# A change to a kernel

A Trainium2 kernel in raw Bass. Each change is traced through the code before it is run; then its result is given, and at the end why.

## The inputs

From the reference program:

~~~python
D_MODEL = 1024
BATCH = 1
SEQ = 1024
DEPTH = 2
GRID_W = 64
CTX_LEN = 256
EPS = 1e-6
F_GROUPS = 4
F_GDIM = 64
F_WIDTH = F_GROUPS * F_GDIM
NA_HEADS = 8
HEAD_DIM = 64
NA_WIDTH = NA_HEADS * HEAD_DIM
NA_WIN_R = 8
NA_WIN_C = 16
ATTN_SCALE = HEAD_DIM ** -0.5
ROPE_BASE = 10000.0
ROPE_HALF = HEAD_DIM // 2
ROPE_PER_AXIS = HEAD_DIM // 4
CONV_WIDTH = 256
CONV_K = 3
N_BRANCH = 3
COL_F = 0
COL_Q = COL_F + F_WIDTH
COL_K = COL_Q + NA_WIDTH
COL_V = COL_K + NA_WIDTH
COL_CX = COL_V + NA_WIDTH
COL_CB = COL_CX + CONV_WIDTH
COL_CC = COL_CB + CONV_WIDTH
COL_G = COL_CC + CONV_WIDTH
IN_WIDTH = COL_G + N_BRANCH * D_MODEL
N_EXPERTS = 16
N_GROUPS = 4
EXPERTS_PER_GROUP = N_EXPERTS // N_GROUPS
TOPK_GROUPS = 1
TOP_K = 2
D_EXPERT = 512
MOE_BLOCK = 128
kernel_name = 'hybrid_fourier_na_conv_grouped_moe_dit'
_drawn_inputs = setup_inputs
def setup_inputs(seed: int = 0) -> dict:
    key = jax.random.key(seed)
    ks = jax.random.split(key, 24)
    D = D_MODEL
    def nrm(k, shape, scale):
        return jax.random.normal(k, shape, jnp.float32) * scale
    return {
        'x': nrm(ks[0], (BATCH, SEQ, D), 1.0),
        'c': nrm(ks[1], (BATCH, D), 1.0),
        'ctx': nrm(ks[2], (BATCH, CTX_LEN, D), 1.0),
        'c_ctx': nrm(ks[3], (D,), 1.0),
        'ada_w': nrm(ks[4], (DEPTH, D, 6 * D), 0.5 * D ** -0.5),
        'ada_b': nrm(ks[5], (DEPTH, 6 * D), 0.02),
        'norm1_g': 1.0 + nrm(ks[6], (DEPTH, D), 0.05),
        'w_in': nrm(ks[7], (DEPTH, D, IN_WIDTH), D ** -0.5),
        'qn_g': 1.0 + nrm(ks[8], (DEPTH, HEAD_DIM), 0.05),
        'kn_g': 1.0 + nrm(ks[9], (DEPTH, HEAD_DIM), 0.05),
        'rpb': nrm(ks[10], (DEPTH, NA_HEADS, 2 * NA_WIN_R - 1, 2 * NA_WIN_C - 1), 0.2),
        'conv_w': nrm(ks[11], (DEPTH, CONV_K, CONV_WIDTH), CONV_K ** -0.5),
        'w_f': nrm(ks[12], (DEPTH, F_WIDTH, D), F_WIDTH ** -0.5),
        'w_na': nrm(ks[13], (DEPTH, NA_WIDTH, D), NA_WIDTH ** -0.5),
        'w_cv': nrm(ks[14], (DEPTH, CONV_WIDTH, D), CONV_WIDTH ** -0.5),
        'w_o': nrm(ks[15], (DEPTH, D, D), D ** -0.5),
        'norm2_g': 1.0 + nrm(ks[16], (DEPTH, D), 0.05),
        'router_w': nrm(ks[17], (D, N_EXPERTS), D ** -0.5),
        'router_b': nrm(ks[18], (N_EXPERTS,), 0.01),
        'w1': nrm(ks[19], (DEPTH, N_EXPERTS, D, D_EXPERT), D ** -0.5),
        'w3': nrm(ks[20], (DEPTH, N_EXPERTS, D, D_EXPERT), D ** -0.5),
        'w2': nrm(ks[21], (DEPTH, N_EXPERTS, D_EXPERT, D), D_EXPERT ** -0.5),
    }
def setup_inputs(seed=0):
    import zlib
    import numpy as np
    out = dict(_drawn_inputs(seed))
    spreads = {}
    factors = {'qn_g': 5.909, 'kn_g': 5.512, 'rpb': 6.499}
    for name, (base, spread) in spreads.items():
        noise = np.random.default_rng([zlib.crc32(name.encode()), seed]).standard_normal(out[name].shape)
        drawn = base * np.exp(spread * noise) if base else spread * noise
        out[name] = __import__('jax').numpy.asarray(drawn.astype(out[name].dtype))
    for name, factor in factors.items():
        out[name] = (out[name] * factor).astype(out[name].dtype)
    return out
~~~

## The kernel

This version passes the check below. Parts that the changes do not touch are left out, as marked.

~~~python
import concourse.bass as bass
from concourse import mybir
from contextlib import ExitStack
import numpy as np
F32 = mybir.dt.float32
F32R = mybir.dt.float32r
I32 = mybir.dt.int32
ALU = mybir.AluOpType
ACT = mybir.ActivationFunctionType
AX = mybir.AxisListType
P = 128
D = 1024
DEPTH = 2
SEQ = 1024
CTX = 256
GRID_W = 64
ROWS = SEQ // GRID_W
EPS = 1e-6
KD = D // P
NTX = SEQ // P
NT = (SEQ + CTX) // P
TOK = SEQ + CTX
# ... lines 23 to 53 left out
C_SEL = C_DCTX + 4 * CTX
# ... lines 55 to 65 left out
A_QK = A_R + 12288
BIAS_SLOT = 2 * LOCAL + CTX
class Count:
    def __init__(self, sem, base=0):
        self.sem, self.base, self.n = sem, base, 0
    def up(self, instruction, by=1):
# ... lines 72 to 74 left out
    def now(self):
        return self.base + self.n
def hybrid_backbone(nc, a, out):
    with ExitStack() as es:
# ... lines 79 to 81 left out
        banks = [w[:, 512 * i:512 * i + 512] for w in wide for i in range(2)]
        banks += [es.enter_context(nc.psum_tensor(f"bank{i}", [P, 512], F32))[:] for i in range(4, 8)]
# ... lines 84 to 146 left out
        state["lasting_sem"] = pool_dma_sem
# ... lines 148 to 179 left out
def keep_turning(s, pe, bank, count):
    for _ in range(count):
        pe.matmul(bank[:, 0:P], s["ident"][:], s["ident"][:], start=True, stop=True)
def tiles_of(rows, k, t0, tn):
    return rows[:, t0 // P:(t0 + tn) // P, k, :]
def by_tile(bank):
    return bank.rearrange("p (t n) -> p t n", n=P)
# ... lines 187 to 221 left out
            dve.tensor_copy(self.rows[32 * j:32 * j + 2], self.s["banks"][6][32 * j:32 * j + 2, :])\
# ... lines 223 to 244 left out
def norm_columns(s, layer, v, w, h):
    src = (s["scale1"][:], s["mod"][:, layer, 0:KD, :], s["mod"][:, layer - 1, 5 * KD:6 * KD, :])[v]
    return [src[:, 4 * h + j, w:w + 1] for j in range(4)]
def w_rows_at():
    base = (6144, 14336, 6144, 8192), (12288, 18432, 10240, 22528)
    return [[A_ATT + at for at in part] for part in base]
def arrive_and_project(s, layer, last):
    nc, sem, place, part, vec, mod, banks = (s[k] for k in ("nc", "sem", "place", "part", "vec", "mod", "banks"))
# ... lines 253 to 288 left out
    work = first + second
    N1 = len(first)
    NF = sum(c == F for c, _ in first)
    place_of = {item: n for n, item in enumerate(work)}
# ... lines 293 to 298 left out
    def bank_of(n):
        c, t = work[n]
# ... lines 301 to 329 left out
    s_trig, s_tab, s_mm, s_free, s_vc = sem("trig_loaded"), sem("tables"), sem("row_product"), sem("f_rows"), \
        sem("v_rows")
    s_sq, s_ss, s_rt, s_ri, s_xr = sem("q_squared"), sem("q_sums"), sem("q_root"), sem("q_rinv"), sem("q_scaled")
    s_rot, s_sin, s_res = sem("q_rot"), sem("q_sin"), sem("qk_rows")
# ... lines 334 to 337 left out
    s_first = s["conv_first"] = s["lasting_sem"]("first_conv_product")
# ... lines 339 to 356 left out
    with nc.Block() as block:
        @block.sync
        def _(sp):
# ... lines 360 to 405 left out
            sp.wait_ge(s_mm, N1)
            load_weights(sp, K)
            for m, (c, t) in enumerate(second):
                if (c, t) == (K, 1):
                    sp.wait_ge(s_mm, N1 + m - 1)
# ... lines 411 to 422 left out
        def _(pe):
# ... lines 424 to 464 left out
            def first_values(k, tiles):
                for t in tiles:
                    mm = split_product(pe, banks[t][:], (HI[:, t, k, :], LO[:, t, k, :]),
                                       (whi[V][:, k], wlo[V][:, k]), k == 0, k == KD - 1)
                    if k == KD - 1:
                        mm.then_inc(s_mm, 1)
            def product_by_chunk(n, between=()):
                c, t = work[n]
# ... lines 473 to 489 left out
                mm.then_inc(s_mm, 1)
            def product(n):
                c, t = work[n]
                m = n - N1
                if m < 0:
                    bank = bank_of(n)
                    if n >= 4:
                        was = work[n - 4][0]
                        pe.wait_ge(s_free if was == F else s_vc, sum(k == was for k, _ in work[:n - 3]))
# ... lines 499 to 505 left out
                else:
                    bank = (4 + m) % 8
# ... lines 508 to 518 left out
                for k in range(KD):
# ... lines 520 to 522 left out
                    mm = split_product(pe, banks[bank][:, 0:width[c]], (HI[:, t, k, :], LO[:, t, k, :]),
                                       (whi[c][:, k], wlo[c][:, k]), k == 0, k == KD - 1)
                mm.then_inc(s_mm, 1)
            if layer == 0:
# ... lines 527 to 546 left out
                for n in range(4, N1):
                    product_by_chunk(n, turn_at.get(work[n], ()))
# ... lines 549 to 559 left out
            for n in range(N1, len(work)):
# ... lines 561 to 573 left out
        def _(act):
# ... lines 575 to 605 left out
            def copy_f(t):
                n = place_of[F, t]
                act.wait_ge(s_mm, n + 1)
                act.activation(U[:, t], banks[bank_of(n)][:, 0:256], ACT.Copy).then_inc(s_free, 1)
            def copy_v(t):
                n = place_of[V, t]
                act.wait_ge(s_mm, n + 1)
# ... lines 613 to 683 left out
            for m, (c, t) in enumerate(second):
# ... lines 685 to 691 left out
                act.wait_ge(s_mm, N1 + m + 1)
# ... lines 693 to 699 left out
        def _(dve):
# ... lines 701 to 751 left out
            def modulate_unit(u):
                dve.wait_ge(s_turn, u + 1)
                for j, (to, of) in enumerate(zip(columns_of(full[u % 2], u), columns_of(banks[5 + u % 2][:], u))):
                    dve.wait_ge(s_kept, chunk_of(u) + j + 1)
                    gain, shift = gain_and_shift(u, j)
                    dve.tensor_scalar(to, of, gain, shift, ALU.mult, ALU.add).then_inc(s_full, 1)
# ... lines 758 to 857 left out
        def _(pool):
# ... lines 859 to 861 left out
            for m, (c, t) in enumerate(second):
# ... lines 863 to 871 left out
                pool.tensor_tensor(o, xr[b].rearrange("p (h d) -> p h d", d=HD), gb, ALU.mult)\
                    .then_inc(s_sin, 1)
                pool.wait_ge(s_sin, m + 1)
# ... lines 875 to 880 left out
def conv_weights(s):
    return s["place"](A_R + 6 * KD * P, 2, KD, 3 * P)
def conv_parts(s):
    n = 3 * KD * P
    hi = [s["part"](A_R + at, KD, 3 * P) for at in (4 * n, 0)]
    lo = [s["part"](A_R + 2 * n + j * n, KD, 3 * P) for j in range(2)]
    return hi, lo
FOLD = NTX // 2
FOLD2 = FOLD // 2
SERIES = ((0, FOLD2, SEQ // 8), (FOLD2 * (SEQ // 8), FOLD2, SEQ // 8), (FOLD * (SEQ // 8), FOLD, SEQ // 4))
TABLE = FOLD * (SEQ // 8) + FOLD * (SEQ // 4)
def cosines(s):
    return s["place"](A_ATT, TABLE)
def sines(s):
    return s["place"](A_R + 3 * KD * P, TABLE)
def folded_rows(s):
    rows = s["place"](A_U, NT, F_WIDTH)
    sums = s["place"](A_R + 3 * KD * P + TABLE + FOLD2 * F_WIDTH, FOLD, F_WIDTH)
    return s["place"](A_R + 3 * KD * P + TABLE, FOLD2, F_WIDTH), sums, rows[:, FOLD:NTX]
def half_spectrum(s, pe, bank, ct, table):
    twice, sums, odd = folded_rows(s)
    for (at, tiles, n), rows, c0 in zip(SERIES, (twice, sums[:, FOLD2:FOLD], odd), (0, SEQ // 8, SEQ // 4)):
        for t in range(tiles):
            mm = pe.matmul(bank[:, c0:c0 + n], rows[:, t, ct * P:(ct + 1) * P], table[:, at + t * n:at + (t + 1) * n],
                           start=t == 0, stop=t == tiles - 1)
    return mm
def conv_branch(s, layer, last):
    nc, sem, place, vec, banks = s["nc"], s["sem"], s["place"], s["vec"], s["banks"]
    part = s["part"]
    HI, LO, YC = part(A_H, NT, KD, P), part(A_X, NT, KD, P), place(A_YC, 2, TOK)
    W = 3 * P
    wb = conv_weights(s)
# ... lines 913 to 918 stand in the diff
    u = place(at, UW)
    xc = [place(at + UW + i * 512, 512) for i in range(2)]
    y = place(A_R + 4 * KD * W + 4096, TOK)
    spans = [(0, 512, 1), (512, 512, 1)] + ([] if last else [(1024, 256, 3)])
    work = [(j, sp) for j in range(2) for sp in spans]
    ada_at = {}
    if layer == 0:
        ada = Modulations(s, FIRST_CHUNKS, CONV_CHUNKS, [place(A_ATT, KD, 512)],
                          place(A_ATT + 4096, 512))
        ada_at = {5: 0, 12: 1}
    segs = [(0, SEQ, 0)] + ([] if last else [(SEQ, CTX, SEQ + 2)])
    s_ahead, s_sine, s_fold = sem("cosines_loaded"), sem("sines_loaded"), sem("rows_folded")
    s_whi, s_wlo, s_mm, s_zero = sem("weights_hi"), sem("weights_lo"), sem("conv_product"), sem("conv_zeros")
    s_x, s_g, s_u, s_y = sem("conv_x"), sem("conv_gate"), sem("conv_u"), sem("conv_y")
    NW = len(spans)
    def load_cosines(sp):
        sp.dma_start(cosines(s), s["a"]["dft"][0]).then_inc(s_ahead, 16)
    def multiplied(eng, n, q):
        if n:
            eng.wait_ge(s_mm, 3 * n + q - 2)
        else:
            eng.wait_ge(s_first, q + 1)
    with nc.Block() as block:
        @block.sync
        def _(sp):
            s["clear_last"](sp)
            if layer == 0:
                for i in range(CONV_CHUNKS):
                    ada.load(sp, i)
            if layer:
                load_cosines(sp)
            sp.wait_ge(s_mm, 3 * NW - 3)
            sp.dma_start(sines(s), s["a"]["dft"][1]).then_inc(s_sine, 16)
            if layer == 0:
                sp.wait_ge(ada.product, CONV_CHUNKS)
                load_cosines(sp)
            sp.wait_ge(s_ahead, 16)
            sp.wait_ge(s_sine, 16)
        @block.tensor
        def _(pe):
            turn = None
            for n, (j, (t0, tn, _)) in enumerate(work):
                if n == 0:
                    continue
                if n >= 2:
                    pe.wait_ge(s_g, n - 1)
                    pe.wait_ge(s_u, n - 1)
                for q in range(3):
                    cols = slice(q * P, (q + 1) * P)
                    for k in range(KD):
                        if n == NW and q == 0:
                            pe.wait_ge(s_whi, k + 1)
                            pe.wait_ge(s_wlo, k + 1)
                        mm = split_product(pe, by_tile(banks[3 * (n % 2) + q][:, 0:tn]), (whi[j][:, k, cols], wlo[j][:, k, cols]),
                                           (tiles_of(HI, k, t0, tn), tiles_of(LO, k, t0, tn)), k == 0, k == KD - 1)
                    mm.then_inc(s_mm, 1)
                    if turn is not None:
                        ada.turn(pe, turn)
                        turn = None
                    if 3 * n + q in ada_at:
                        turn = ada_at[3 * n + q]
                        ada.multiply(pe, turn)
            if layer == 0:
                pe.wait_ge(ada.kept, CONV_CHUNKS)
            pe.wait_ge(s_ahead, 16)
# ... lines 984 to 989 stand in the diff
                act.activation(whi[1][:, k], wb[:, 1, k], ACT.Copy).then_inc(s_whi, 1)
            for n, (j, (t0, tn, _)) in enumerate(work):
                multiplied(act, n, 0)
                if n >= 2:
                    act.wait_ge(s_u, n - 1)
                act.activation(xc[n % 2][:, 0:tn], banks[3 * (n % 2)][:, 0:tn], ACT.Copy).then_inc(s_x, 1)
                multiplied(act, n, 1)
                act.activation(YC[:, j, t0:t0 + tn], banks[3 * (n % 2) + 1][:, 0:tn], ACT.Copy).then_inc(s_g, 1)
            act.wait_ge(s_g, len(work))
        @block.vector
        def _(dve):
            for k in range(KD):
                dve.wait_ge(s_whi, k + 1)
                dve.tensor_tensor(wlo[1][:, k], wb[:, 1, k], whi[1][:, k].bitcast(F32), ALU.subtract).then_inc(s_wlo, 1)
            dve.memset(u, 0.0).then_inc(s_zero, 1)
            twice, sums, odd = folded_rows(s)
            dve.tensor_tensor(sums, U[:, 0:FOLD], U[:, FOLD:NTX], ALU.add).then_inc(s_fold, 1)
            dve.wait_ge(s_fold, 1)
            dve.tensor_tensor(odd, U[:, 0:FOLD], U[:, FOLD:NTX], ALU.subtract).then_inc(s_fold, 1)
            dve.tensor_tensor(twice, sums[:, 0:FOLD2], sums[:, FOLD2:FOLD], ALU.add).then_inc(s_fold, 1)
            dve.wait_ge(s_fold, 3)
            dve.tensor_tensor(sums[:, FOLD2:FOLD], sums[:, 0:FOLD2], sums[:, FOLD2:FOLD], ALU.subtract)\
                .then_inc(s_fold, 1)
            dve.wait_ge(s_zero, 1)
            if layer == 0:
                ada.clear_rows(dve)
            keep = None
            done = Count(s_y)
            for n, (j, (t0, tn, off)) in enumerate(work):
                for q in range(3):
                    if q == 2:
# ... lines 1021 to 1024 left out
                        dve.tensor_tensor(u[:, off + t0:off + t0 + tn], banks[3 * (n % 2) + 2][:, 0:tn],
                                          xc[n % 2][:, 0:tn], ALU.mult).then_inc(s_u, 1)
# ... lines 1027 to 1034 left out
                dve.wait_ge(s_u, n + 1)
                for t0, tn, off in segs:
# ... lines 1037 to 1046 left out
                    dve.wait_ge(s_g, n + 1)
# ... lines 1048 to 1051 left out
def fourier_branch(s, layer, last):
    nc, sem, place, banks = s["nc"], s["sem"], s["place"], s["banks"]
    U, FT = place(A_U, NT, F_WIDTH), place(A_FT, 2, TOK)
    H = SEQ // 2
    at = A_R
    at += 8192
    small = place(at, 4, P)
    dctx = place(at + 512, 2, 2, CTX)
    ab = place(at + 1536, 4, 512)
    s_qk = sem("attention_inputs_loaded")
    NL = 1 + NTX + (0 if last else 1) + 2
    at = A_R + 16384
    odd = [place(at + i * H, H) for i in range(2)]
    mid = place(at + 2 * H, 2)
    alt = place(at + 2 * H + 8, 2)
    s_small, s_mm, s_ab, s_fm, s_f, s_odd = sem("dft_small_loaded"), sem("dft_product"), sem("dft_copied"), \
        sem("dft_channels"), sem("ft_written"), sem("odd_copied")
    s_mid = sem("middle_copied")
    with nc.Block() as block:
        @block.sync
        def _(sp):
            s["clear_last"](sp)
            consts = s["a"]["consts"]
            sp.dma_start(small, consts[:, C_DFT:C_DFT + 4 * P].rearrange("p (a b) -> p a b", b=P)).then_inc(s_small, 16)
            sp.dma_start(alt, consts[:, C_ALT:C_ALT + 2]).then_inc(s_small, 16)
            sp.dma_start(dctx, consts[:, C_DCTX:C_DCTX + 4 * CTX].rearrange("p (a b c) -> p a b c", b=2, c=CTX))\
                .then_inc(s_small, 16)
            load_queries_and_keys(s, sp, 0, last, s_qk, s_qk)
            load_bias_rows(s, sp, layer, 0, 0, s_qk)
            sp.wait_ge(s_qk, 16 * NL)
        @block.tensor
        def _(pe):
            def over_tokens(bank, n, ct, tiles, rhs):
                for m, t in enumerate(tiles):
# ... lines 1086 to 1097 stand in the diff
                for w in range(2):
                    mm = pe.matmul(banks[4 + 2 * ct + w][:, 0:H], small[:, w, :], ab[:, 2 * w + ct, :], start=True,
                                   stop=True)
                mm.then_inc(s_fm, 1)
            pe.wait_ge(s_mid, 2)
            pe.matmul(banks[3][:, 0:2], small[:, 0, :], mid, start=True, stop=True).then_inc(s_fm, 1)
            if not last:
                for w in range(2):
                    for ct in range(2):
                        if w == 1 and ct == 1:
                            pe.wait_ge(s_f, 5)
                        over_tokens(2 * w + ct, CTX, ct, range(NTX, NT), lambda m: dctx[:, m, w, :])
                pe.wait_ge(s_ab, 12)
                pe.wait_ge(s_odd, 2)
                for ct in range(2):
                    for w in range(2):
                        mm = pe.matmul(banks[4 + ct][:, 0:CTX], small[:, 2 + w, :], ab[:, 2 * w + ct, 0:CTX],
                                       start=w == 0, stop=w == 1)
                    mm.then_inc(s_fm, 1)
        @block.scalar
        def _(act):
            for i in range(4):
# ... lines 1120 to 1140 stand in the diff
        def _(dve):
            for ct in range(2):
                dve.wait_ge(s_fm, ct + 1)
                dve.wait_ge(s_odd, ct + 1)
                dve.tensor_tensor(FT[:, ct, 0:H], banks[4 + 2 * ct][:, 0:H], odd[ct], ALU.add).then_inc(s_f, 1)
                dve.tensor_tensor(FT[:, ct, H + 1:SEQ], banks[4 + 2 * ct][:, H - 1:0:-1], odd[ct][:, H - 1:0:-1],
                                  ALU.subtract).then_inc(s_f, 1)
            dve.wait_ge(s_fm, 3)
            dve.tensor_copy(FT[:, :, H:H + 1], banks[3][:, 0:2].unsqueeze(2)).then_inc(s_f, 1)
            if not last:
                for ct in range(2):
                    dve.wait_ge(s_fm, 4 + ct)
                    dve.tensor_copy(FT[:, ct, SEQ:TOK], banks[4 + ct][:, 0:CTX]).then_inc(s_f, 1)
            dve.wait_ge(s_f, 5 if last else 7)
def attention_inputs(s):
    place = s["place"]
    qs, ks = place(A_QK, NT, P), place(A_QK + TOK, NT, P)
    return qs, ks, [place(A_QK + 2 * TOK + i * BIAS_SLOT, BIAS_SLOT) for i in range(3)]
def load_queries_and_keys(s, sp, pair, last, q_loaded, k_loaded):
    qs, ks, _ = attention_inputs(s)
    cols = slice(pair * P, (pair + 1) * P)
    sp.dma_start(ks, s["k_rows"][:, cols].rearrange("(t p) d -> p t d", p=P)).then_inc(k_loaded, 16)
    for rb in range(2):
        rows = s["q_rows"][rb * 512:(rb + 1) * 512, cols].rearrange("(r b c) d -> b r c d", r=BLOCK_R, b=4)
        for cb in range(4):
            sp.dma_start(qs[:, 4 * rb + cb], rows[cb]).then_inc(q_loaded, 16)
    if not last:
        sp.dma_start(qs[:, NTX:NT], s["q_rows"][SEQ:TOK, cols].rearrange("(t p) d -> p t d", p=P)).then_inc(q_loaded, 16)
def load_bias_rows(s, sp, layer, pair, k, loaded):
    to = attention_inputs(s)[2][(pair * 6 + k) % 3]
    for h in range(2):
        c0 = h * (LOCAL + CTX)
        sp.dma_start(to[:, c0:c0 + LOCAL], s["a"]["bias"][layer, pair, k, :, h]).then_inc(loaded, 16)
def attention(s, layer, last):
    nc, sem, place, banks, wide, ident = s["nc"], s["sem"], s["place"], s["banks"], s["wide"], s["ident"]
# ... lines 1176 to 1180 left out
    QT = [place(at + b * 2 * TOK, TOK) for b in range(2)]
    KT = [place(at + b * 2 * TOK + TOK, TOK) for b in range(2)]
    at += 4 * TOK
    KEYS = LOCAL + CTX
    pr = [[place(at + (2 * b + h) * KEYS, KEYS) for h in range(2)] for b in range(2)]
    at += 4 * KEYS
    qs, ks, bias = attention_inputs(s)
    at = A_QK + 2 * TOK + 3 * BIAS_SLOT
    PT = 11 * P
    pt = [place(at + b * PT, PT) for b in range(2)]
    at += 2 * PT
    st = [place(at + b * 8, 8) for b in range(4)]
    NB = 8
    PER = NB if last else NB + 2
    tiles = [(pair, j) for pair in range(PAIRS) for j in range(PER)]
    N = len(tiles)
    steps = []
    for pair in range(PAIRS):
        if pair == 0:
            steps += [("turn", 0, 0), ("turn", 0, 1)]
        for j in range(PER):
            steps.append(("tile", pair * PER + j, 0))
            if j in (4, 5) and pair + 1 < PAIRS:
                steps.append(("turn", pair + 1, j - 4))
    load_of = [0, 1, 1, 2, 3, 4, 4, 5]
    last_user = [0, 2, 3, 4, 6, 7]
    s_zero, s_q, s_k = sem("bias_zeros"), sem("q_loaded"), sem("k_loaded")
    s_v = [sem(f"v_loaded_{b}") for b in range(2)]
    s_bias = [sem(f"bias_loaded_{i}") for i in range(3)]
    s_kt, s_qc, s_kc = sem("qk_turned"), sem("q_copied"), sem("k_copied")
    s_sc, s_bi, s_nm = sem("scores"), sem("biased"), sem("neg_max")
    s_pr, s_ri = sem("probs"), sem("inverse_sums")
    s_t = [sem(f"probs_turned_{i}") for i in range(3)]
    s_c = [sem(f"turned_copied_{i}") for i in range(3)]
    s_pv, s_at, s_ahead = sem("weighted"), sem("normalised"), sem("gate_weights_loaded")
# ... lines 1216 to 1221 stand in the diff
        if not local(n):
            return ctx
        rb, cb = divmod(j, 4)
        near = [VW[pair % 2][:, cb * 4 + rb + g, h * 64:(h + 1) * 64] for g in range(3)]
        return near + ctx if h == 0 else ctx + near
    def turned(n, h, m):
        b = pt[n % 2]
        if m == 4:
            return b[:, (8 + h) * P:(9 + h) * P]
        return b[:, (4 * h + m) * P:(4 * h + m + 1) * P]
    with nc.Block() as block:
        @block.sync
        def _(sp):
            s["clear_last"](sp)
            def load_qk(pair):
                sp.wait_ge(s_kt, 4 * pair)
                load_queries_and_keys(s, sp, pair, last, s_q, s_k)
            def load_v(pair, w):
                b, cols = pair % 2, slice(pair * P, (pair + 1) * P)
                if w == 0:
                    if pair >= 2:
                        sp.wait_ge(s_pv, (pair - 1) * PER)
                    sp.dma_start(VC[b], s["v_rows"][SEQ:TOK, cols].rearrange("(t p) d -> p t d", p=P))\
                        .then_inc(s_v[b], 16)
                grid = s["v_rows"][0:SEQ, cols].rearrange("(r c) d -> r c d", c=GRID_W)
                for g in range(4):
                    sp.dma_start(VW[b][:, 4 * w + g], grid[4 * g:4 * g + 4, KEY_C0[w]:KEY_C0[w] + KEY_C])\
                        .then_inc(s_v[b], 16)
            def load_bias(pair, k):
                n = pair * 6 + k
                if n >= 3:
                    was = n - 3
                    sp.wait_ge(s_bi, 2 * ((was // 6) * PER + last_user[was % 6] + 1))
                load_bias_rows(s, sp, layer, pair, k, s_bias[n % 3])
            sp.sem_inc(s_q, 16 * NQD)
            sp.sem_inc(s_k, 16)
            sp.sem_inc(s_bias[0], 32)
            load_bias(0, 1)
            for w in range(4):
                load_v(0, w)
            load_bias(0, 2)
            for pair in range(PAIRS):
                more = pair + 1 < PAIRS
                for k in range(6):
                    if pair or k >= 3:
                        load_bias(pair, k)
                    if more and k == (3 if pair == 0 else 0):
                        load_qk(pair + 1)
                    if more and k >= 2:
                        load_v(pair + 1, k - 2)
            sp.wait_ge(s_kt, 4 * PAIRS)
            load_gate_weights(s, sp, layer, 0, 0, 0, s_ahead)
            sp.wait_ge(s_ahead, 16)
        @block.gpsimd
        def _(pool):
            for i in range(3):
                pool.memset(bias[i][:, LOCAL:LOCAL + CTX], 0.0).then_inc(s_zero, 1)
            pool.wait_ge(s_zero, 3)
        @block.tensor
        def _(pe):
            def turn(pair, half):
                if half == 0:
                    if pair == 1:
                        keep_turning(s, pe, banks[0], 8)
                    pe.wait_ge(s_q, 16 * NQD * (pair + 1))
# ... lines 1287 to 1293 stand in the diff
                        mm.then_inc(s_kt, 1)
                    else:
                        pe.sem_inc(s_kt, 1)
            def scores(n):
                pair, j = tiles[n]
                q, k = QT[pair % 2], KT[pair % 2]
                parts = [[], []]
                if local(n):
                    rb, cb = divmod(j, 4)
                    grid = k[:, 0:SEQ].rearrange("p (r c) -> p r c", c=GRID_W)
                    near = grid[:, 4 * rb:4 * rb + KEY_R, KEY_C0[cb]:KEY_C0[cb] + KEY_C]
                    parts[0] = [(0, LOCAL, near[0:64]), (LOCAL, P, k[0:64, SEQ:SEQ + P]),
                                (LOCAL + P, P, k[0:64, SEQ + P:TOK])]
                    parts[1] = [(0, CTX, k[64:128, SEQ:TOK]), (CTX, 256, near[64:128, 0:8]),
                                (CTX + 256, P, near[64:128, 8:12])]
                else:
                    parts = [[(0, CTX, k[64 * h:64 * h + 64, SEQ:TOK])] for h in range(2)]
                for m in range(len(parts[0])):
                    for h in range(2):
                        c0, w, keys = parts[h][m]
                        mm = pe.matmul(wide[h][:, c0:c0 + w], q[64 * h:64 * h + 64, j * P:(j + 1) * P], keys,
                                       start=True, stop=True)
                mm.then_inc(s_sc, 1)
            def turn_probs(n):
                k = KEYS // P if local(n) else CTX // P
                for h in range(2):
                    pe.wait_ge(s_pr, 2 * n + h + 1)
                    if n:
                        pe.wait_ge(s_c[h], n)
                    for m in range(min(k, 4)):
                        mm = pe.transpose(banks[4 + h][:, m * P:(m + 1) * P], pr[n % 2][h][:, m * P:(m + 1) * P],
                                          ident[:])
                    mm.then_inc(s_t[h], 1)
            def turn_rest(n):
                k = KEYS // P if local(n) else CTX // P
                pe.wait_ge(s_ri, n + 1)
                if n:
                    pe.wait_ge(s_c[2], n)
                if k > 4:
                    for h in range(2):
                        pe.transpose(banks[6][:, h * P:(h + 1) * P], pr[n % 2][h][:, 4 * P:5 * P], ident[:])
                ri = st[n % 4][:, 6:8].unsqueeze(2).broadcast_to([P, 2, 64])
                for h in range(2):
                    mm = pe.matmul(banks[6][64 * h:64 * h + 64, 2 * P:3 * P], ri[:, h], ident[:], start=True, stop=True)
                mm.then_inc(s_t[2], 1)
            def weigh(n):
                pair = tiles[n][0]
                if tiles[n][1] == 0:
                    pe.wait_ge(s_v[pair % 2], 16 * 17 * (pair // 2 + 1))
                for i in range(3):
                    pe.wait_ge(s_c[i], n + 1)
                if n:
                    pe.wait_ge(s_at, n)
                v = [groups_of(n, h) for h in range(2)]
                k = len(v[0])
                for m in range(k):
                    for h in range(2):
                        mm = pe.matmul(banks[7][64 * h:64 * h + 64, 0:P], v[h][m], turned(n, h, m), start=m == 0,
                                       stop=m == k - 1)
                mm.then_inc(s_pv, 1)
            done, turns = 0, 0
            for step, (what, i, half) in enumerate(steps):
                keys_in_scores = step > 0 and steps[step - 1][0] == "turn"
                if what == "tile" and keys_in_scores and i >= 1:
# ... lines 1358 to 1364 stand in the diff
                    turn(i, half)
                    turns += 1
                    continue
                scores(i)
                done += 1
                if i >= 1:
                    if not keys_in_scores:
                        turn_probs(i - 1)
                    turn_rest(i - 1)
                if i >= 2:
                    weigh(i - 2)
            turn_probs(N - 1)
            turn_rest(N - 1)
            weigh(N - 2)
            weigh(N - 1)
            pe.wait_ge(s_bi, 2 * N)
            keep_turning(s, pe, banks[0], 3)
        @block.vector
        def _(dve):
# ... lines 1384 to 1390 stand in the diff
                x = st[n % 4]
                pair, j = tiles[n]
                w = KEYS if local(n) else CTX
                dve.wait_ge(s_sc, n + 1)
                if n >= 2:
                    dve.wait_ge(s_t[2], n - 1)
                for h in range(2):
                    if local(n):
                        load = pair * 6 + load_of[j]
                        if h == 0:
                            dve.wait_ge(s_bias[load % 3], 32 * (load // 3 + 1))
                        to_add = bias[load % 3][:, h * LOCAL:h * LOCAL + KEYS]
                    else:
                        to_add = bias[0][:, LOCAL:KEYS]
                    dve.tensor_tensor_reduce(out=pr[n % 2][h][:, 0:w], in0=wide[h][:, 0:w], in1=to_add, scale=1.0,
                                             scalar=-3e38, op0=ALU.add, op1=ALU.max,
                                             accum_out=x[:, h:h + 1]).then_inc(s_bi, 1)
                    dve.wait_ge(s_bi, 2 * n + h + 1)
                    dve.tensor_scalar(x[:, 2 + h:3 + h], x[:, h:h + 1], -1.0, None, ALU.mult).then_inc(s_nm, 1)
            def invert(n):
                x = st[n % 4]
                dve.wait_ge(s_pr, 2 * n + 2)
                dve.reciprocal(x[:, 6:8], x[:, 4:6]).then_inc(s_ri, 1)
            def copy_turned(n):
                w = 512 if local(n) else CTX
                dve.wait_ge(s_t[1], n + 1)
                if n >= 2:
                    dve.wait_ge(s_pv, n - 1)
                dve.tensor_copy(pt[n % 2][:, 512:512 + w], banks[5][:, 0:w]).then_inc(s_c[1], 1)
            def normalise(n):
                pair, j = tiles[n]
                inverse = pt[n % 2][:, 10 * P:11 * P]
                dve.wait_ge(s_pv, n + 1)
                dve.wait_ge(s_c[2], n + 1)
                if local(n):
                    rb, cb = divmod(j, 4)
                    to = ATT[:, pair, 0:SEQ].rearrange("p (r c) -> p r c", c=GRID_W)
                    to = to[:, BLOCK_R * rb:BLOCK_R * (rb + 1), BLOCK_C * cb:BLOCK_C * (cb + 1)]
                    dve.tensor_tensor(to, banks[7][:, 0:P].rearrange("p (r c) -> p r c", c=BLOCK_C),
                                      inverse.rearrange("p (r c) -> p r c", c=BLOCK_C), ALU.mult).then_inc(s_at, 1)
                else:
                    dve.tensor_tensor(ATT[:, pair, j * P:(j + 1) * P], banks[7][:, 0:P], inverse, ALU.mult)\
                        .then_inc(s_at, 1)
            dve.wait_ge(s_zero, 3)
            turns = 0
            for what, i, half in steps:
                if what == "turn":
                    copy_keys(i, half, turns)
                    turns += 1
                    continue
                if i >= 1:
                    invert(i - 1)
                add_bias(i)
                if i >= 1:
                    copy_turned(i - 1)
                if i >= 2:
                    normalise(i - 2)
            invert(N - 1)
            copy_turned(N - 1)
            normalise(N - 2)
            normalise(N - 1)
            dve.wait_ge(s_at, N)
        @block.scalar
        def _(act):
            def copy_queries(pair, half, turns):
                act.wait_ge(s_kt, 2 * turns + 1)
                if not half:
                    act.activation(QT[pair % 2][:, 0:SEQ], wide[0][:], ACT.Copy).then_inc(s_qc, 1)
# ... lines 1459 to 1465 stand in the diff
                act.wait_ge(s_nm, 2 * n + h + 1)
                act.activation(pr[n % 2][h][:, 0:w], pr[n % 2][h][:, 0:w], ACT.Exp, bias=x[:, 2 + h:3 + h],
                               accum_out=x[:, 4 + h:5 + h]).then_inc(s_pr, 1)
            def copy_first(n):
                w = 512 if local(n) else CTX
                act.wait_ge(s_t[0], n + 1)
                if n >= 2:
                    act.wait_ge(s_pv, n - 1)
                act.activation(pt[n % 2][:, 0:w], banks[4][:, 0:w], ACT.Copy).then_inc(s_c[0], 1)
            def copy_rest(n):
                c = slice(0, 3 * P) if local(n) else slice(2 * P, 3 * P)
                act.wait_ge(s_t[2], n + 1)
                act.activation(pt[n % 2][:, 8 * P + c.start:8 * P + c.stop], banks[6][:, c], ACT.Copy).then_inc(s_c[2], 1)
            turns = 0
            for what, i, half in steps:
                if what == "turn":
                    copy_queries(i, half, turns)
                    turns += 1
                    continue
                if i >= 1:
                    copy_first(i - 1)
                exponentials(i, 0)
                if i >= 1:
                    copy_rest(i - 1)
                exponentials(i, 1)
            copy_first(N - 1)
            copy_rest(N - 1)
            act.wait_ge(s_c[2], N)
GATE_KS = (2, 2, 4)
GATE_AT = (0, 2 * KD + 6, KD + 2)
GATE_SLOT = 3072
WO_AHEAD = 8
# ... lines 1498 to 1503 left out
def merged_rows(s, last):
    return s["place"](A_R, KD, SEQ if last else TOK)
# ... lines 1506 to 1511 left out
def gates_and_merge(s, layer, last):
    nc, sem, place, banks, part = s["nc"], s["sem"], s["place"], s["banks"], s["part"]
    HI, LO = part(A_H, NT, KD, P), part(A_X, NT, KD, P)
    MERGED = merged_rows(s, last)
    ROW = SEQ if last else TOK
# ... lines 1517 to 1603 left out
    with nc.Block() as block:
# ... lines 1605 to 1638 left out
        def _(pe):
            pe.sem_inc(s_bm, NS)
            def body(q, i, b, modulate, ahead):
                ks, whi, wlo = GATE_KS[q], slot_hi[q][b], slot_lo[q][b]
                for span, (t0, tn) in enumerate(spans):
# ... lines 1644 to 1657 left out
                    for k in range(ks):
                        mm = split_product(pe, banks[2 * pair + 1][:, 0:tn], (whi[:, KD + k, :], wlo[:, KD + k, :]),
                                           (src_hi[q][:, k, t0:t0 + tn], src_lo[q][:, k, t0:t0 + tn]), k == 0, k == ks - 1)
# ... lines 1661 to 1861 left out
def broadcast_columns(s, pe, columns, bank):
    for j, col in enumerate(columns):
        mm = pe.matmul(bank[:, j * P:(j + 1) * P], col.broadcast_to([P, P]), s["ident"][:], start=True, stop=True)
    return mm
def mix_and_route(s, layer, last):
    nc, sem, place, vec, mod, banks, part = (s[k] for k in ("nc", "sem", "place", "vec", "mod", "banks", "part"))
    NQ = NTX if last else NT
    NW = 1 if last else 2
    MERGED, MLO, MHI = merged_rows(s, last), part(A_R, KD, SEQ if last else TOK), part(A_H, NT, KD, P)
# ... lines 1871 to 1900 left out
    nb, acc, nbr, cmp, cols, before = cell(8), cell(EXP), cell(EXP), cell(EXP), cell(8), cell(EXP)
# ... lines 1902 to 1910 left out
    s_mm, s_t, s_x = sem("out_product"), sem("gated_out"), sem("x_updated")
# ... lines 1912 to 1925 left out
    s["first_w2"] = s["lasting_sem"]("first_w2_loaded")
    s_half0 = [s_w1, s_w0]
    if last:
        s_half0, s["second_w3"] = [s_w0, sem("w3_loaded")], s["lasting_sem"]("second_w3_loaded")
# ... lines 1930 to 1934 left out
    s["second_tokens"] = s["lasting_sem"]("second_tokens")
# ... lines 1936 to 1947 left out
    with nc.Block(no_gpsimd_drain=True) as block:
        @block.sync
        def _(sp):
# ... lines 1951 to 1975 left out
            for t in range(NQ):
                if t == NQ - 1:
                    if last:
                        sp.wait_ge(s_mm, 2 * NQ)
# ... lines 1980 to 2016 left out
        def _(pe):
            def product(t, h, turned=None):
# ... lines 2019 to 2030 left out
                mm.then_inc(s_mm, 1)
# ... lines 2032 to 2125 left out
        def _(act):
# ... lines 2127 to 2172 left out
            def round_first(i):
                act.wait_ge(s_mm, 2 * NQ)
# ... lines 2175 to 2219 left out
        def _(dve):
            step = Count(s_c)
            def do(instruction):
                step.up(instruction)
                dve.wait_ge(s_c, step.now())
# ... lines 2225 to 2228 left out
            def update(t, h):
                n, cs = order(t, h), slice(h * 512, (h + 1) * 512)
                dve.wait_ge(s_mm, n + 1)
# ... lines 2232 to 2440 left out
def experts(s, layer, last):
    nc, sem, place, banks, part, vec = (s[k] for k in ("nc", "sem", "place", "banks", "part", "vec"))
    MAXB = ((SEQ if last else TOK) * 2 + EXP * (P - 1)) // P
# ... lines 2444 to 2482 left out
    s_tx, s_xh, s_xl, s_h1, s_h3, s_sl, s_g = sem("slots_turned"), sem("slots_hi"), sem("slots_lo"), \
# ... lines 2484 to 2489 left out
    else:
        s["y_early"] = [s["lasting_sem"](f"y_loaded_{t}") for t in range(2)]
# ... lines 2492 to 2504 left out
    with nc.Block(no_gpsimd_drain=True) as block:
        @block.sync
        def _(sp):
# ... lines 2508 to 2566 left out
            if not last:
# ... lines 2568 to 2570 left out
                sp.dma_start(place(A_H, NT, D)[:, 0:NTX], s["x_rows"][0:SEQ].rearrange("(t p) d -> p t d", p=P))\
# ... lines 2572 to 2596 left out
        def _(pe):
# ... lines 2598 to 2600 left out
            def turn_slots(half, b, n):
                if half == 0:
                    pe.wait_ge(s_xb[b], n // 2 * 16 + 16)
                pe.wait_ge(s_xh, n * 4 + (2 * half + 2))
                for j in range(4):
                    mm = pe.transpose(banks[half][:, j * P:(j + 1) * P],
                                      xb[b][:, (4 * half + j) * P:(4 * half + j + 1) * P], ident[:])
# ... lines 2608 to 2624 left out
            def turn_gated(r, b):
                pe.wait_ge(s_g, r * 2 + (b + 2))
# ... lines 2627 to 2698 left out
        def _(act):
# ... lines 2700 to 2709 left out
            act.wait_ge(s["tokens_sent"], 32 * ((SEQ if last else TOK) // P))
# ... lines 2711 to 2714 left out
            def copy_turned(half, b, n):
                act.wait_ge(s_tx, n * 2 + (half + 1))
                for to in (xraw[b], xhi[b]):
                    act.activation(to[:, 4 * half:4 * half + 4].rearrange("p a b -> p (a b)"), banks[half][:], ACT.Copy)\
                        .then_inc(s_xh, 1)
            def silu(n):
                act.wait_ge(s_h1, n + 2)
                act.wait_ge(s_g, n + 1)
                act.activation(sl, banks[2][:], ACT.Silu).then_inc(s_sl, 1)
            def copy_h3(n):
                act.wait_ge(s_h3, n + 2)
                act.wait_ge(s_g, n + 1)
# ... lines 2727 to 2784 left out
        def _(dve):
# ... lines 2786 to 2800 left out
            def leave_second():
                for half in range(2):
                    dve.wait_ge(s_xh, 2 * half + 10)
                    at = slice(4 * half, 4 * half + 4)
# ... lines 2805 to 2839 left out
            if not last:
# ... lines 2841 to 2849 left out
                for i, (c, n, ks) in enumerate(pieces):
# ... lines 2851 to 2856 left out
                    dve.tensor_copy(hi[:, ks], raw[:, ks]).then_inc(s_nhi, 1)
                    dve.wait_ge(s_nhi, i + 1)
                    dve.tensor_tensor(lo[:, ks], raw[:, ks], hi[:, ks].bitcast(F32), ALU.subtract).then_inc(s_nlo, 1)
# ... lines 2860 to 2862 left out
        def _(pool):
            pool.sem_inc(s_g, 1)
            pool.sem_inc(s_xl, 2)
            def leave_turned(half, b, n):
                pool.wait_ge(s_xh, n * 4 + (2 * half + 6))
                at = slice(4 * half, 4 * half + 4)
                pool.tensor_tensor(xlo[b][:, at], xraw[b][:, at], xhi[b][:, at].bitcast(F32), ALU.subtract)\
                    .then_inc(s_xl, 1)
            def gate(n):
                pool.wait_ge(s_sl, n + 2)
                pool.wait_ge(s_3c, n + 2)
                pool.tensor_tensor(gl, h3, sl, ALU.mult).then_inc(s_g, 1)
# ... lines 2875 to 2934 left out
            pool.wait_ge(s_g, R * 2 + 2)
# ... lines 2936 to 2946 left out
def _constants():
# ... lines 2948 to 2950 left out
    for i, length in enumerate((SEQ, CTX)):
# ... lines 2952 to 2956 left out
    angle = 2 * np.pi * (np.outer(np.arange(CTX), np.arange(CTX)) % CTX) / CTX
    d = np.stack([np.cos(angle), np.sin(angle)]).reshape(2, 2, P, CTX).transpose(2, 1, 0, 3)
    c[:, C_DCTX:C_DCTX + 4 * CTX] = d.reshape(P, 4 * CTX)
    c[:, C_SEL:C_SEL + 2] = np.arange(P)[:, None] % 32 == np.arange(2)
    c[:, C_ALT:C_ALT + 2] = 1 - 2 * (np.arange(P)[:, None] % 2)
    t = np.arange(SEQ)
# ... lines 2963 to 2969 left out
    for first, step, tiles in ((0, 4, FOLD2), (2, 4, FOLD2), (1, 2, FOLD)):
        angle = 2 * np.pi * (np.outer(np.arange(tiles * P), np.arange(first, SEQ // 2, step)) % SEQ) / SEQ
# ... lines 2972 to 3007 left out
def kernel(**inputs):
# ... lines 3009 to 3062 left out
    return run(nc, [feeds], core_ids=[0]).results[0]["out_x"][:, 0:SEQ]
~~~

## The check

Each version is built for the chip and then run in the instruction-level simulator with its race detector on. The run must end, and the outputs must be finite and agree with the reference within bounds. A version can fail by a data race, a semaphore race, a deadlock, NaN or inf, wrong values, a read of memory that it has not written, or a refusal by the build. The simulator fills memory that was never written with NaN and refuses most reads of bytes that still belong to an earlier tile.

## Change 1, to the kernel above

~~~diff
--- before.py
+++ after.py
@@ -913,6 +913,7 @@
     whi, wlo = conv_parts(s)
     s_first = s["conv_first"]
     s_cos = s["cosine_first"] = s["lasting_sem"]("first_cosine_product")
+    s_sin = s["sine_first"] = s["lasting_sem"]("first_sine_product")
     U = place(A_U, NT, F_WIDTH)
     at = A_ATT + 4096 + 512
     UW = TOK + 4
@@ -984,6 +985,11 @@
             pe.wait_ge(s_fold, 4)
             for ct in range(2):
                 half_spectrum(s, pe, banks[6 + ct], ct, cosines(s)).then_inc(s_cos, 1)
+            pe.wait_ge(s_sine, 16)
+            pe.wait_ge(s_g, len(work) - 1)
+            pe.wait_ge(s_u, len(work) - 1)
+            for ct in range(2):
+                half_spectrum(s, pe, banks[2 - ct], ct, sines(s)).then_inc(s_sin, 1)
         @block.scalar
         def _(act):
             for k in range(KD):
@@ -1086,12 +1092,10 @@
                     mm = pe.matmul(banks[bank][:, 0:n], U[:, t, ct * P:(ct + 1) * P], rhs(m), start=m == 0,
                                    stop=m == len(tiles) - 1)
                 mm.then_inc(s_mm, 1)
-            for ct in range(2):
-                half_spectrum(s, pe, banks[2 + ct], ct, sines(s)).then_inc(s_mm, 1)
             pe.wait_ge(s_small, 48)
             for ct in range(2):
                 for t in range(FOLD2):
-                    mm = pe.matmul(banks[ct][:, 0:1], folded_rows(s)[0][:, t, ct * P:(ct + 1) * P], alt[:, 0:1],
+                    mm = pe.matmul(banks[3 * ct][:, 0:1], folded_rows(s)[0][:, t, ct * P:(ct + 1) * P], alt[:, 0:1],
                                    start=t == 0, stop=t == FOLD2 - 1)
                 mm.then_inc(s_mm, 1)
                 pe.wait_ge(s_ab, 6 + 2 * ct)
@@ -1120,21 +1124,21 @@
                 if i < 2:
                     act.wait_ge(s["cosine_first"], i + 1)
                 else:
-                    act.wait_ge(s_mm, i - 1)
+                    act.wait_ge(s["sine_first"], i - 1)
                 in_order = ab[:, i, :].rearrange("p (m e) -> p e m", e=4)
-                bank = banks[(6, 7, 2, 3)[i]][:, 0:H]
+                bank = banks[(6, 7, 2, 1)[i]][:, 0:H]
                 act.activation(in_order[:, 0:4:2], bank[:, 0:H // 2].rearrange("p (e m) -> p e m", e=2), ACT.Copy)\
                     .then_inc(s_ab, 1)
                 act.activation(ab[:, i, :].rearrange("p (m e) -> p e m", e=2)[:, 1], bank[:, H // 2:H], ACT.Copy)\
                     .then_inc(s_ab, 1)
             for ct in range(2):
-                act.wait_ge(s_mm, 3 + ct)
-                act.activation(mid[:, ct:ct + 1], banks[ct][:, 0:1], ACT.Copy).then_inc(s_mid, 1)
+                act.wait_ge(s_mm, 1 + ct)
+                act.activation(mid[:, ct:ct + 1], banks[3 * ct][:, 0:1], ACT.Copy).then_inc(s_mid, 1)
                 act.wait_ge(s_fm, ct + 1)
                 act.activation(odd[ct], banks[5 + 2 * ct][:, 0:H], ACT.Copy).then_inc(s_odd, 1)
             if not last:
                 for i in range(4):
-                    act.wait_ge(s_mm, 5 + i)
+                    act.wait_ge(s_mm, 3 + i)
                     act.activation(ab[:, i, 0:CTX], banks[i][:, 0:CTX], ACT.Copy).then_inc(s_ab, 1)
                 act.wait_ge(s_ab, 12)
         @block.vector
@@ -1216,6 +1220,8 @@
     NQD = NB + (0 if last else 1)
     def local(n):
         return tiles[n][1] < NB
+    def turned_bank(pair, half):
+        return 4 if pair == 0 and half else 0
     def groups_of(n, h):
         pair, j = tiles[n]
         ctx = [VC[pair % 2][:, m, h * 64:(h + 1) * 64] for m in range(2)]
@@ -1287,7 +1293,8 @@
                     pe.wait_ge(s_k, 16 * (pair + 1))
                 q_tiles = range(8, NTX if last else NT) if half else range(8)
                 k_tiles = range(8, NT) if half else range(8)
-                for bank, src, of in ((0, qs, q_tiles), (2, ks, k_tiles)):
+                base = turned_bank(pair, half)
+                for bank, src, of in ((base, qs, q_tiles), (base + 2, ks, k_tiles)):
                     for i, t in enumerate(of):
                         mm = pe.transpose(banks[bank + i // 4][:, i % 4 * P:(i % 4 + 1) * P], src[:, t], ident[:])
                     if of:
@@ -1358,7 +1365,7 @@
                     turn_probs(i - 1)
                 if done:
                     pe.wait_ge(s_bi, 2 * done)
-                if turns:
+                if turns and step > 1:
                     pe.wait_ge(s_qc, turns)
                     pe.wait_ge(s_kc, turns)
                 if what == "turn":
@@ -1384,7 +1391,8 @@
             def copy_keys(pair, half, turns):
                 dve.wait_ge(s_kt, 2 * turns + 2)
                 if half:
-                    dve.tensor_copy(KT[pair % 2][:, SEQ:TOK], banks[2][:, 0:CTX]).then_inc(s_kc, 1)
+                    dve.tensor_copy(KT[pair % 2][:, SEQ:TOK], banks[turned_bank(pair, 1) + 2][:, 0:CTX])\
+                        .then_inc(s_kc, 1)
                 else:
                     dve.tensor_copy(KT[pair % 2][:, 0:SEQ], wide[1][:]).then_inc(s_kc, 1)
             def add_bias(n):
@@ -1459,7 +1467,8 @@
                 elif last:
                     act.sem_inc(s_qc, 1)
                 else:
-                    act.activation(QT[pair % 2][:, SEQ:TOK], banks[0][:, 0:CTX], ACT.Copy).then_inc(s_qc, 1)
+                    act.activation(QT[pair % 2][:, SEQ:TOK], banks[turned_bank(pair, 1)][:, 0:CTX], ACT.Copy)\
+                        .then_inc(s_qc, 1)
             def exponentials(n, h):
                 x = st[n % 4]
                 w = KEYS if local(n) else CTX
~~~

### Trace

1. The diff, hunk by hunk.
 - Conv, line 913: new lasting semaphore `s_sin`, stored as `s["sine_first"]`.
 - Conv PE tail: waits on `s_sine`, `s_g`, `s_u`, then two sine products into `banks[2 - ct]`, incrementing `s_sin`.
 - Fourier PE: the sine products leave; the alternating product moves from `banks[ct]` to `banks[3 * ct]`.
 - Fourier ACT: waits on `sine_first`; the bank tuple becomes `(6, 7, 2, 1)`; the `s_mm` thresholds fall by 2.
 - Attention: `turned_bank` gives 4 for pair 0 half 1, else 0. PE, DVE and ACT use it.
 - Attention PE loop: `if turns:` becomes `if turns and step > 1:`.

2. Conv banks. Products go to `3 * (n % 2) + q`. Layer 0 has 6 work items, the last layer 4, so the final item is odd (banks 3, 4, 5) and item len-2 is even (banks 0, 1, 2). Can a reader still be on bank 1 or 2? Bank 1 is read by the `s_g` copy and bank 2 by the `s_u` product, each once per n. The waits for len-1 cover items 0 to len-2. The last item's readers touch only banks 3 to 5. Closed by the two waits.

3. Sine operands. `sines(s)` starts at A_R+3072 and is 512+1024=1536 long, ending at A_R+4608. `twice` runs to 5120 and `sums` to 6144. The weight parts sit at 0, 6144, 9216 and 12288, each 3072 long, so none covers the table. PE waits `s_sine` 16, one DMA's full count, and `s_fold` 4 was waited for before the cosines. SP's sine load waits for `s_mm` 3*NW-3, which earlier PE work gives. No cycle. The operands are those used before, at the same shapes.

4. The new semaphore. `s_sin` lasts across blocks as `s_cos` does: two increments per layer, and Fourier's waits are `i - 1`, namely 1 for i=2 and 2 for i=3. Each wait needs its own product, and PE matmuls complete in order (the Trainium skill, TensorE page). The left-out lines hold the lasting allocator; nothing printed shows a limit being reached.

5. Fourier mapping. ct=0 is in bank 2 and i=2 reads bank 2; ct=1 is in bank 1 and i=3 reads bank 1. `ab[:, 2*w+ct]` therefore gets the right rows. PE's waits `s_ab` 6 and 8 still cover i=2 and i=3.

6. Fourier bank reuse. Alternating products go to banks 0 and 3 while ACT reads 6, 7, 2, 1, so no bank is shared. `s_mm` now counts 1, 2 for these and 3 to 6 for context products; ACT waits 1+ct and 3+i. The middle product writes bank 3 after `s_mid` 2, when ACT has read column 0 there. Context products into banks 1 and 2 follow `s_ab` 8; bank 0 follows `s_mid` 2; bank 3 follows `s_f` 5, after DVE's copy. Closed.

7. Attention, layer 0. Step 0 turns into banks 0 to 3. Step 1, with no wait on the copies, turns query tiles 8, 9 into bank 4 and key tiles 8, 9 into bank 6. ACT and DVE meanwhile read `wide[0]` (banks 0, 1) and `wide[1]` (banks 2, 3). Banks are disjoint. ACT's half 1 reads bank 4 and DVE's reads bank 6, matching. Step 2 waits `s_qc` 2 and `s_kc` 2 before `scores(0)` writes `wide`. The `s_kt` increments are on transposes: 1, 2, 3, 4, all on PE matmuls in order. Layer 0 is sound here.

8. Attention, last layer. `q_tiles` in half 1 is `range(8, NTX)` = range(8, 8), empty. The loop then takes `pe.sem_inc(s_kt, 1)` instead of an increment on a transpose. Step 1 therefore begins, for the first `of`, with a bare increment. Which wait stood ahead of it? Formerly `if turns:` made PE wait `s_qc` 1 and `s_kc` 1, which come only after ACT and DVE copied half 0, hence after both half 0 transposes' increments. That wait is now skipped because step is 1. `done` is 0, so `s_bi` is not waited for either. The printed `s_q` wait sits under `if half == 0`, and `s_k` is nested with it.

9. Does program order on PE hold the bare increment back? The Trainium skill's PSUM page says a sequencer-only instruction, semaphore operations included, waits only for earlier instructions to be dispatched, not to complete, and that such an increment is no completion signal. Half 0 queues 8 query and 8 key transposes, 16 in all, inside the 64-deep queue. So the bare increment can land before them.

10. Count it. Intended: query transposes 1, key transposes 2, bare 3, half 1 keys 4. ACT waits `2 * turns + 1` = 1 before copying `wide[0]`; DVE waits `2 * turns + 2` = 2 before copying `wide[1]`. With the bare increment early, ACT's 1 can be met with the queries still being turned, and DVE's 2 can be met by query increment plus bare increment with the keys in banks 2, 3 unfinished. Two different increments can meet one wait.

11. Is this confined to pair 0? For pairs 1 and up, step is above 1, so `s_qc` and `s_kc` are still waited for and the earlier increments are complete before each bare one. ACT's own `act.sem_inc(s_qc, 1)` may also run ahead of its half 0 copy now, but step 2 waits `s_qc` 2, which needs both. Only `s_kt` at pair 0 of the last layer is exposed.

12. Weighing. The conv and Fourier moves close by explicit waits, and layer 0's turn has separate banks. The fault met first is the `s_kt` wait in the last layer, where an empty query half leaves a bare increment unordered with matmul completions. The unfinished-bank read follows from it. The semaphore race should be reported first; a residual chance remains that the check treats PE's bare increment as ordered behind its transposes. The forecast is a semaphore race.

Verdict before the run: it fails with a semaphore race (chance of passing: 35 in 100).

### Result

The version failed with a semaphore race.

~~~text
SemaphoreRace: Activation (I-19278) waits for semaphore $108 qk_turned_10 >= 1, which can be met by PE (I-17299) (incremented it to 1) and also by PE (I-17299) (incremented it to 1), PE (I-17307) (incremented it to 2), PE (I-17308) (incremented it to 3), PE (I-17310) (incremented it to 4): on hardware the wait may pass after either.
~~~

## Trying a fix

Steps 8 to 10 found it: on `qk_turned_10`, I-17299 and I-17307 end the query and key transposes, I-17308 is the bare `pe.sem_inc(s_kt, 1)`, and I-17310 ends half 1. A repair can order I-17308 behind both completions while keeping the early turn.

~~~diff
--- before.py
+++ after.py
@@ -1301,4 +1301,5 @@
                         mm.then_inc(s_kt, 1)
                     else:
+                        pe.wait_ge(s_kt, 4 * pair + 2)
                         pe.sem_inc(s_kt, 1)
             def scores(n):
~~~

The bare increment now follows the two completions of half 0, so ACT's wait for 1 and DVE's wait for 2 have only their own increments. The count is 4 * pair + 2, already issued on PE, so no deadlock arises. ACT's bare `s_qc` increment may still run early, but PE waits for 2 and needs both. The main risk is a fault in the moved sine products that this message hid. Chance of passing: 87 in 100.

The patched version passed the check.

The run confirms that ordering PE's bare increment behind half 0's transposes satisfies the check; the patched version was not run on a chip. It cures the fault and keeps the whole change, including the separate banks. In the last layer PE's sequencer no longer runs ahead of half 0's transposes. For later pairs the new wait repeats an order that the `s_qc` and `s_kc` waits already give.

## Why change 1 failed

The Trainium skill's PSUM page supplies the rule: a sequencer-only instruction waits only for earlier ones to be dispatched, so its increment is no completion signal. An increment that a wait did not count, but that could stand in for a counted one, is safe only when ordered after the wait or after the counted increments. Before change 1, PE's waits for `s_qc` and `s_kc` gave that order.

By that rule a chip could be harmed: ACT may copy `wide[0]` while its banks are still being written.

The trace in hindsight. The forecast was right. Step 8 decided it, by asking which wait had stood before the bare increment; step 9 supplied the rule, and step 10 counted how the increment could stand in for a completion. The message settles step 12's doubt whether the check orders PE's bare increment behind its transposes: it does not. The patched version keeps the conv, Fourier and bank 4 moves that steps 2 to 7 closed, and also the early `act.sem_inc(s_qc, 1)` of step 11, so the check accepts them together. Step 4 leans on the lasting allocator, whose lines are left out. The trace named an unfinished-bank read as a consequence, not as a separate fault; the patched version removes its cause.

To carry over. When a change drops a wait on an engine, look for a bare `sem_inc` that the wait had been ordering, such as one in an empty-range branch, and count whether it can fill in for a completion increment on the same semaphore.
